# A change to a kernel

A Trainium2 kernel in raw Bass. Each change is traced through the code before it is run; then its result is given, and at the end why.

## The inputs

From the reference program:

~~~python
D_MODEL = 1024
BATCH = 1
SEQ = 256
DEPTH = 1
D_RNN = D_MODEL
N_RNN_BLOCKS = 8
RNN_BLOCK = D_RNN // N_RNN_BLOCKS
RNN_CONV_W = 4
LRU_C = 8.0
D_CONF = D_MODEL
CONF_CONV_W = 31
N_GROUPS = 4
EXPERTS_PER_GROUP = 8
N_EXPERTS = N_GROUPS * EXPERTS_PER_GROUP
TOP_K_IN_GROUP = 2
D_EXPERT = 256
RMS_EPS = 1e-6
LN_EPS = 1e-5
SPLITS = (D_RNN, 2 * D_RNN, 2 * D_RNN + D_CONF, 2 * D_RNN + 2 * D_CONF,
          2 * D_RNN + 2 * D_CONF + D_MODEL)
D_IN_PROJ = 2 * D_RNN + 2 * D_CONF + 2 * D_MODEL
kernel_name = "hawk_conformer_hmoe_block"
_drawn_inputs = setup_inputs
def setup_inputs(seed: int = 0) -> dict:
    key = jax.random.key(seed)
    ks = jax.random.split(key, 24)
    f32 = jnp.float32
    L = DEPTH
    def nrm(k, shape, scale):
        return jax.random.normal(k, shape, f32) * scale
    a0 = jax.random.uniform(ks[6], (L, D_RNN), f32, 0.9, 0.999)
    return {
        "x": jax.random.normal(ks[0], (BATCH, SEQ, D_MODEL), f32),
        "g_mix": 1.0 + nrm(ks[1], (L, D_MODEL), 0.01),
        "w_in": nrm(ks[2], (L, D_MODEL, D_IN_PROJ), D_MODEL ** -0.5),
        "rnn_conv_w": nrm(ks[3], (L, RNN_CONV_W, D_RNN), RNN_CONV_W ** -0.5),
        "rnn_conv_b": nrm(ks[4], (L, D_RNN), 0.01),
        "lru_w_r": nrm(ks[5], (L, N_RNN_BLOCKS, RNN_BLOCK, RNN_BLOCK), RNN_BLOCK ** -0.5),
        "lru_b_r": nrm(ks[7], (L, N_RNN_BLOCKS, RNN_BLOCK), 0.01),
        "lru_w_i": nrm(ks[8], (L, N_RNN_BLOCKS, RNN_BLOCK, RNN_BLOCK), RNN_BLOCK ** -0.5),
        "lru_b_i": nrm(ks[9], (L, N_RNN_BLOCKS, RNN_BLOCK), 0.01),
        "lru_a_param": jnp.log(a0) - jnp.log1p(-a0),
        "w_rnn_out": nrm(ks[10], (L, D_RNN, D_MODEL), D_RNN ** -0.5),
        "conf_conv_w": nrm(ks[11], (L, CONF_CONV_W, D_CONF), CONF_CONV_W ** -0.5),
        "conf_conv_b": nrm(ks[12], (L, D_CONF), 0.01),
        "conf_ln_g": 1.0 + nrm(ks[13], (L, D_CONF), 0.01),
        "conf_ln_b": nrm(ks[14], (L, D_CONF), 0.01),
        "w_conf_out": nrm(ks[15], (L, D_CONF, D_MODEL), D_CONF ** -0.5),
        "w_out": nrm(ks[16], (L, D_MODEL, D_MODEL), D_MODEL ** -0.5),
        "g_ffn": 1.0 + nrm(ks[17], (L, D_MODEL), 0.01),
        "w_group_router": nrm(ks[18], (L, D_MODEL, N_GROUPS), D_MODEL ** -0.5),
        "b_group_router": nrm(ks[19], (L, N_GROUPS), 0.01),
        "w_expert_router": nrm(ks[20], (L, D_MODEL, N_EXPERTS), D_MODEL ** -0.5),
        "b_expert_router": nrm(ks[21], (L, N_EXPERTS), 0.01),
        "w_gate": nrm(ks[22], (L, N_EXPERTS, D_MODEL, D_EXPERT), D_MODEL ** -0.5),
        "w_up": nrm(ks[23], (L, N_EXPERTS, D_MODEL, D_EXPERT), D_MODEL ** -0.5),
        "w_down": nrm(jax.random.fold_in(key, 99), (L, N_EXPERTS, D_EXPERT, D_MODEL), D_EXPERT ** -0.5),
        "g_final": 1.0 + nrm(jax.random.fold_in(key, 100), (D_MODEL,), 0.01),
    }
def setup_inputs(seed=0):
    import zlib
    import numpy as np
    out = dict(_drawn_inputs(seed))
    spreads = {}
    factors = {'g_mix': 12.03,
     'rnn_conv_b': 8.801,
     'lru_b_r': 36.98,
     'lru_b_i': 29.551,
     'conf_ln_g': 200.0,
     'conf_ln_b': 200.0,
     'b_group_router': 21.568,
     'b_expert_router': 64.0,
     'g_final': 181.31,
     'conf_conv_b': 8.0,
     'g_ffn': 8.0}
    for name, (base, spread) in spreads.items():
        noise = np.random.default_rng([zlib.crc32(name.encode()), seed]).standard_normal(out[name].shape)
        drawn = base * np.exp(spread * noise) if base else spread * noise
        out[name] = __import__('jax').numpy.asarray(drawn.astype(out[name].dtype))
    for name, factor in factors.items():
        out[name] = (out[name] * factor).astype(out[name].dtype)
    return out
~~~

## The kernel

This version passes the check below. Parts that the changes do not touch are left out, as marked.

~~~python
from contextlib import ExitStack
import concourse.bass as bass
from concourse import mybir
F32 = mybir.dt.float32
F32R = mybir.dt.float32r
BF16 = mybir.dt.bfloat16
I32 = mybir.dt.int32
ALU = mybir.AluOpType
ACT = mybir.ActivationFunctionType
ENG = mybir.EngineType
AX = mybir.AxisListType.X
P = 128
T = 256
TC = T // P
D = 1024
KC = D // P
CONVW = 31
RNNW = 4
LRU_C = 8.0
RMS_EPS = 1e-6
LN_EPS = 1e-5
NG = 4
NE = 32
PER_GROUP = NE // NG
FE = 256
FC = FE // P
SLOTS = 64
QUAD = 4
NQ = NE // QUAD
PANEL = 2048
PN = PANEL // KC
SEG = D // PN
NMIX = 9 * SEG
EXSLOTS = 3 * QUAD
K_CONF, K_RNN, K_GELU, K_SPLIT, K_WOUT = 0, 2 * SEG, 3 * SEG, 4 * SEG, 8 * SEG
HI_SLOT, MIX_SLOT = SEG, 2 * SEG
R_GMIX, R_RCB, R_RCW, R_BR, R_BI, R_A, R_CCB, R_LNG, R_LNB, R_GFFN, R_CCW = 0, 1, 2, 6, 7, 8, 9, 10, 11, 12, 13
NROW = R_CCW + CONVW
def bcast(ap, axis, n):
    shape = list(ap.shape)
    shape[axis] = n
    return ap.broadcast_to(shape)
def build(nc, x, g_mix, w_in, rnn_conv_w, rnn_conv_b, lru_w_r, lru_b_r, lru_w_i, lru_b_i, lru_a_param,
# ... lines 44 to 48 left out
    def sb(name, shape, dt=F32, where=None):
        return (where or stack).enter_context(nc.sbuf_tensor(name, shape, dt))
    def loop(engine, lo, hi):
        return nc.Fori(lo, hi, engines=(engine,), hint_back_edge=True)
    def sem(name):
        return stack.enter_context(nc.semaphore(name))
    with stack:
        with ExitStack() as alias:
            ring = sb("ring", [P, EXSLOTS, PANEL], F32, alias)
        ring_r = sb("ring_r", [P, EXSLOTS, PANEL], F32R)
        hres = sb("hres", [P, TC, D])
        actT = sb("actT", [P, KC, T])
        par = sb("par", [P, KC, NROW])
# ... lines 62 to 74 left out
        ssp = sb("ssp", [P, TC, SEG])
        u_hi = sb("u_hi", [P, KC, T], F32R, mixer_mem)
        u_lo = sb("u_lo", [P, KC, T], F32R, mixer_mem)
        MIXER = [("bufA", RNNW - 1), ("cpad", CONVW - 1), ("bufC", 0), ("bufG", 0), ("gateA", 0),
                 ("bufB", 0), ("bufD", 0), ("gateB", 0)]
        with ExitStack() as alias:
            bufA, cpad, bufC, bufG, gateA, bufB, bufD, gateB = (
                sb(name, [P, KC, T + pad], F32, alias) for name, pad in MIXER)
        bufA_r, cpad_r, bufC_r, bufG_r, gateA_r, _, _, _ = (
            sb(name + "_r", [P, KC, T + pad], F32R, mixer_mem) for name, pad in MIXER)
        vecs = bufB[0:NROW, 0:4, :].rearrange("p a b -> p (a b)")
        xn = bufD[:, :, :].rearrange("p (t a) b -> p t (a b)", t=TC)
# ... lines 87 to 89 left out
        lnw = sb("lnw", [P, 3, T], F32, mixer_mem)
        mixer_mem.close()
        moe_mem = stack
        xslot = sb("xslot", [P, KC, QUAD * SLOTS], F32, moe_mem)
        hn_hi = sb("hn_hi", [P, TC, D], F32R, moe_mem)
        hn_lo = sb("hn_lo", [P, TC, D], F32R, moe_mem)
        sel = sb("sel", [P, TC, QUAD * SLOTS], F32R, moe_mem)
# ... lines 97 to 109 left out
        ps = stack.enter_context(nc.psum_tensor("ps", [P, 8, 512], F32))
# ... lines 111 to 113 left out
        router_in = sem("router_in")
        gfin_in = sem("gfin_in")
        mixw_full = [sem(f"mixw_full{i}") for i in range(SEG)]
        ex_full = [sem(f"ex_full{i}") for i in range(EXSLOTS)]
        out_done = sem("out_done")
        gp_step = sem("gp_step")
        dve_step = sem("dve_step")
# ... lines 121 to 130 left out
        dve_split = sem("dve_split")
# ... lines 132 to 134 left out
        pe_chunk = sem("pe_chunk")
# ... lines 136 to 141 left out
        dve_conv = sem("dve_conv")
# ... lines 143 to 148 left out
        pe_wout = sem("pe_wout")
# ... lines 150 to 163 left out
        dve_comb = sem("dve_comb")
        dve_rankT = sem("dve_rankT")
        rounds_ready = sem("rounds_ready")
        rankq_in = sem("rankq_in")
# ... lines 168 to 173 left out
        pe_gu = sem("pe_gu")
# ... lines 175 to 180 left out
        pe_down = sem("pe_down")
# ... lines 182 to 189 left out
        def rows_by_chunk(w):
            return w.rearrange("(k p) n -> p k n", p=P)
        win_v = rows_by_chunk(w_in[0])
        tail_v = [rows_by_chunk(w[0]) for w in (w_rnn_out, w_conf_out, w_out)]
        SEG_RNN, SEG_GELU, SEG_CVAL, SEG_CGATE, SEG_GA, SEG_GB = range(6)
        def slot_kn(t, s):
            return t[:, s, :].rearrange("p (k n) -> p k n", k=KC)
        param_rows = [(R_GMIX, g_mix), (R_CCW, conf_conv_w[0]), (R_RCW, rnn_conv_w[0]), (R_RCB, rnn_conv_b),
                      (R_CCB, conf_conv_b), (R_GFFN, g_ffn),
# ... lines 199 to 203 left out
        def _(sp):
            for tc in range(TC):
                sp.dma_start(hres[:, tc, :], x_v[:, tc, :]).then_inc(x_in[tc], 16)
            for r, v in param_rows[:5]:
                sp.dma_start(vecs[r:r + v.shape[0], :], v).then_inc(vec_in, 16)
            def expert_panels(q, pair):
                for j in range(2):
                    e = q * QUAD + (2 * pair + j)
                    yield 6 * pair + 2 * j, w_gate, e
                    yield 6 * pair + 2 * j + 1, w_up, e
                for j in range(2):
                    yield 6 * pair + 4 + j, w_down, q * QUAD + (2 * pair + j)
            def load_expert(s, w, e):
                if w is w_down:
                    src = w[0, bass.ds(e, 1), :, :].rearrange("a (f p) n -> p (a f) n", p=P)
                    dst = ring[:, s, :].rearrange("p (f n) -> p f n", f=FC)
                else:
                    src = w[0, bass.ds(e, 1), :, :].rearrange("a (k p) n -> p (a k) n", p=P)
                    dst = slot_kn(ring, s)
                sp.dma_start(dst, src).then_inc(ex_full[s], 16)
            first = [p for pair in range(2) for p in expert_panels(0, pair)]
            order = [(seg, p) for p in range(SEG) for seg in (SEG_CVAL, SEG_CGATE)]
            order += [(seg, p) for seg in (SEG_RNN, SEG_GELU, SEG_GA, SEG_GB, 6, 7, 8) for p in range(SEG)]
            for k in range(NMIX):
                if k >= SEG:
                    sp.wait_ge(pe_chunk, KC + 2 * (k - SEG + 1))
                seg, p = order[k]
                if seg < 6:
                    src = win_v[:, :, seg * D + p * PN: seg * D + (p + 1) * PN]
                else:
                    src = tail_v[seg - 6][:, :, p * PN:(p + 1) * PN]
                sp.dma_start(slot_kn(ring, MIX_SLOT + k % SEG), src).then_inc(mixw_full[k % SEG], 16)
                if k >= K_RNN and k % 2 == 0 and first[0][0] < HI_SLOT:
                    load_expert(*first.pop(0))
            for s, w, e in sorted(first, key=lambda panel: panel[0]):
                if s < MIX_SLOT:
                    sp.wait_ge(pe_wout, 2 * (s - HI_SLOT + 1))
                load_expert(s, w, e)
            sp.wait_ge(dve_rankT, 1)
            for q in range(NQ):
                sp.dma_start(rank_q[:, q, :], rankT[q * QUAD:(q + 1) * QUAD, :]).then_inc(rankq_in, 16)
            sp.wait_ge(rounds_ready, 1)
            n_rounds = nc.values_load(rounds[0:1, 0:1], engines=[ENG.SP], min_val=1, max_val=4)
            with loop(ENG.SP, 1, n_rounds * NQ) as g:
                q = g % NQ
                for pair in range(2):
                    for k, (s, w, e) in enumerate(expert_panels(q, pair)):
                        if k == 0:
                            sp.wait_ge(pe_gu, (g - 1) * 2 + (pair + 1))
                        if k == 4:
                            sp.wait_ge(pe_down, (g - 1) * 2 + (pair + 2))
                        load_expert(s, w, e)
            for tc in range(TC):
                sp.wait_ge(dve_out, tc + 1)
                sp.dma_start(out_v[:, tc, :], hres[:, tc, :]).then_inc(out_done, 16)
            sp.wait_ge(out_done, 16 * TC)
        @block.gpsimd
        def _(gp):
# ... lines 262 to 268 left out
            def link(ins):
                n[0] += 1
                ins.then_inc(gp_step, 1)
                gp.wait_ge(gp_step, n[0])
# ... lines 273 to 298 left out
        def _(act):
# ... lines 300 to 313 left out
            def take_segment(seg, func, dst, before=None):
                base = KC + KC * seg
                with loop(ENG.Activation, 0, KC // 4) as i:
                    for b in range(4):
                        if before:
                            before(i * 4 + b)
                        act.wait_ge(pe_chunk, i * 4 + (base + b + 1))
                        act.activation(dst(i * 4 + b), ps[:, b, 0:T], func).then_inc(act_evac, 1)
            def take_conformer(lo, hi):
                with loop(ENG.Activation, lo, hi) as i:
                    for b in range(4):
                        act.wait_ge(pe_chunk, i * 4 + (KC + b + 1))
                        c = bass.ds(i * 2 + b % 2, 1)
                        d = cpad[:, c, CONVW - 1:] if b < 2 else gateA[:, c, :]
                        act.activation(d.rearrange("p a b -> p (a b)"), ps[:, b, 0:T],
                                       ACT.Identity if b < 2 else ACT.Sigmoid).then_inc(act_evac, 1)
            def weight_hi(n):
                act.wait_ge(mixw_full[n % SEG], 16 * ((K_SPLIT + n) // SEG + 1))
                if n >= SEG:
                    act.wait_ge(pe_chunk, KC + 2 * (K_SPLIT + n - SEG + 1))
                act.activation(ring_r[:, HI_SLOT + n % SEG, :], ring[:, MIX_SLOT + n % SEG, :], ACT.Copy
                               ).then_inc(act_whi, 1)
            def take_panel(k, func, dst, before=None):
                for m in (2 * k, 2 * k + 1):
                    c = m % KC
                    act.wait_ge(pe_chunk, KC + m + 1)
                    if before:
                        before(c)
                    act.activation(dst[:, c, 0:T], ps[:, m % 4, 0:T], func).then_inc(act_evac, 1)
            def take_ga(p):
                take_panel(K_SPLIT + p, ACT.Sigmoid, gateA, before=lambda c: act.wait_ge(dve_cmul, c + 1))
            def take_gb(p):
                take_panel(K_SPLIT + SEG + p, ACT.Sigmoid, gateB)
            def take_ya(p):
                take_panel(K_SPLIT + 2 * SEG + p, ACT.Identity, bufD)
# ... lines 349 to 361 left out
                act.activation((bufC, bufD)[w][:, c, :], ps[:, 4 + m % 4, 0:T], ACT.Sigmoid,
                               bias=par[:, c, row:row + 1]).then_inc(act_lru, 1)
            weight_hi(2)
            take_ga(0)
            act.wait_ge(dve_lsc, 1)
            act.wait_ge(act_lru, 2 * KC)
            act.wait_ge(dve_conv4, KC)
# ... lines 369 to 372 left out
                act.wait_ge(act_lru, 2 * KC + c + 1)
                act.activation(bufC[:, c, :], bufC[:, c, :], ACT.Exp, scale=lsc[:, 7, c:c + 1]
                               ).then_inc(act_lru, 1)
            weight_hi(3)
            take_ga(1)
            weight_hi(4)
            act.wait_ge(dve_lru, 1)
            act.wait_ge(act_lru, 4 * KC)
            act.activation(bufB[:, :, :], bufC[:, :, :], ACT.Square).then_inc(act_lru, 1)
            take_ga(2)
            weight_hi(5)
            act.wait_ge(dve_lru, 2)
            act.activation(bufA[:, :, 0:T], bufB[:, :, :], ACT.Sqrt, scale=-1.0).then_inc(act_lru, 1)
            take_ga(3)
            weight_hi(6)
            take_gb(0)
            act.wait_ge(dve_lru, 4)
            act.activation(bufA_r[:, :, 0:T], bufG[:, :, :], ACT.Copy).then_inc(act_split, 1)
            act.wait_ge(dve_cent, 1)
            act.activation(bufB[:, :, :], cpad[:, :, CONVW - 1:], ACT.Square).then_inc(act_sq, 1)
            weight_hi(7)
            take_gb(1)
# ... lines 395 to 408 left out
            act.wait_ge(act_silu, KC)
            act.activation(cpad_r[:, :, 0:T], bufC[:, :, :], ACT.Copy).then_inc(act_split, 1)
            weight_hi(12)
            take_ya(2)
# ... lines 413 to 421 left out
            def squares(p):
                for tc in range(TC):
                    act.wait_ge(dve_h, 2 * p + tc + 1)
                    act.activation(bufC[:, 2 * p + tc, :], hres[:, tc, p * PN:(p + 1) * PN], ACT.Square,
                                   accum_out=ssp[:, tc, p:p + 1]).then_inc(act_ssq, 1)
            def take_hT(p):
                for c in (2 * p, 2 * p + 1):
                    act.wait_ge(pe_hT, c + 1)
                    act.activation(actT[:, c, :], ps[:, c % 2, 0:T], ACT.Identity).then_inc(act_hT, 1)
# ... lines 431 to 449 left out
            def weighted_hi(pair, downs, weights):
                act.wait_ge(pe_down, downs)
                act.wait_ge(dve_ws, weights)
                act.activation(y_hi[:, :], ps[:, 6:8, :].rearrange("p a b -> p (a b)"), ACT.Copy,
                               scale=wslot[:, pair:pair + 1]).then_inc(act_yhi, 1)
# ... lines 455 to 478 left out
        def _(v):
            n = [0]
            def step(ins):
                n[0] += 1
                ins.then_inc(dve_step, 1)
                return n[0]
            def link(ins):
                v.wait_ge(dve_step, step(ins))
# ... lines 487 to 515 left out
            for c in range(KC):
                v.tensor_scalar(wrt[:, c, :], wrt[:, c, :], par[:, c, R_GFFN:R_GFFN + 1], None, ALU.mult
                                ).then_inc(dve_gw, 1)
            def conv(lo, hi, src, acc, dst, taps, w_row, b_row, before, done, halfway=None):
                per = 2 * (taps - 1)
                base = n[0] - lo * per
                with loop(ENG.DVE, lo, hi) as i:
                    before(i)
                    for k in range(taps):
                        if halfway and k == taps // 2:
                            halfway()
                        for j in range(2):
                            c = bass.ds(i * 2 + j, 1)
                            s = src[:, c, k:k + T].rearrange("p a b -> p (a b)")
                            a, d = (x(c, j).rearrange("p a b -> p (a b)") for x in (acc, dst))
                            w = par[:, c, w_row + k:w_row + k + 1].rearrange("p a b -> p (a b)")
                            if k == 0:
                                b = par[:, c, b_row:b_row + 1].rearrange("p a b -> p (a b)")
                                ins = v.tensor_scalar(a, s, w, b, ALU.mult, ALU.add)
                            else:
                                v.wait_ge(dve_step, i * per + (base + 2 * (k - 1) + j + 1))
                                ins = v.scalar_tensor_tensor(out=d if k == taps - 1 else a, in0=s, scalar=w,
                                                             in1=a, op0=ALU.mult, op1=ALU.add)
                            ins.then_inc(done if k == taps - 1 else dve_step, 1)
                n[0] += per * (hi - lo)
            def gated(i):
                v.wait_ge(act_evac, i * 4 + (KC + 4))
                for j in range(2):
                    cc = bass.ds(i * 2 + j, 1)
                    c = cpad[:, cc, CONVW - 1:].rearrange("p a b -> p (a b)")
                    v.tensor_tensor(c, c, gateA[:, cc, :].rearrange("p a b -> p (a b)"), ALU.mult
                                    ).then_inc(dve_cmul, 1)
                v.wait_ge(dve_cmul, i * 2 + 2)
            def conformer_conv(lo, hi, halfway=None):
                conv(lo, hi, cpad, lambda c, j: cacc[:, j:j + 1, :], lambda c, j: cpad[:, c, CONVW - 1:],
                     CONVW, R_CCW, R_CCB, gated, dve_conv, halfway)
            def weight_lo(n):
                v.wait_ge(act_whi, n + 1)
                v.tensor_tensor(ring_r[:, MIX_SLOT + n % SEG, :], ring[:, MIX_SLOT + n % SEG, :],
                                ring_r[:, HI_SLOT + n % SEG, :].bitcast(F32), ALU.subtract).then_inc(dve_wlo, 1)
            def operand_lo(count, lo, full, hi):
                v.wait_ge(act_split, count)
                v.tensor_tensor(lo, full, hi.bitcast(F32), ALU.subtract).then_inc(dve_split, 1)
            v.wait_ge(gp_step, 13)
            conformer_conv(0, 3)
            conv(0, KC // 2, bufA, lambda c, j: bufB[:, c, :], lambda c, j: bufB[:, c, :], RNNW, R_RCW, R_RCB,
                 lambda i: v.wait_ge(act_evac, i * 2 + (3 * KC + 2)), dve_conv4)
            operand_lo(1, u_lo[:, :, :], actT[:, :, :], u_hi[:, :, :])
            weight_lo(0)
            weight_lo(1)
            conformer_conv(3, 4, halfway=lambda: weight_lo(2))
            weight_lo(3)
            v.wait_ge(act_lru, 2 * KC)
            v.wait_ge(dve_conv4, KC)
            v.tensor_tensor(bufD[:, :, :], bufD[:, :, :], bufB[:, :, :], ALU.mult).then_inc(dve_lru, 1)
            weight_lo(4)
            v.wait_ge(act_lru, 4 * KC + 1)
            v.scalar_tensor_tensor(out=bufB[:, :, :], in0=bufB[:, :, :], scalar=1.0, in1=bufA[:, :, 0:T],
                                   op0=ALU.add, op1=ALU.mult).then_inc(dve_lru, 1)
            weight_lo(5)
            v.wait_ge(act_lru, 4 * KC + 2)
            v.tensor_tensor(bufD[:, :, :], bufD[:, :, :], bufA[:, :, 0:T], ALU.mult).then_inc(dve_lru, 1)
            v.wait_ge(dve_lru, 3)
            for c in range(KC):
# ... lines 580 to 582 left out
            v.wait_ge(act_evac, 5 * KC)
            v.tensor_tensor(bufG[:, :, :], bufG[:, :, :], bufB[:, :, :], ALU.mult).then_inc(dve_lru, 1)
            centred = cpad[:, :, CONVW - 1:]
            v.wait_ge(pe_sum, 1)
# ... lines 587 to 605 left out
            for p in range(SEG):
                weight_lo(3 * SEG + 2 + p)
                for c in (2 * p, 2 * p + 1):
                    v.wait_ge(pe_chunk, KC + 7 * KC + c + 1)
                    v.tensor_tensor(gateB[:, c, :], gateB[:, c, :], ps[:, c % 4, 0:T], ALU.mult).then_inc(dve_yb, 1)
                    v.wait_ge(dve_yb, 2 * c + 1)
                    v.tensor_tensor(gateA[:, c, :], gateA[:, c, :], gateB[:, c, :], ALU.add).then_inc(dve_yb, 1)
                for c in (2 * p, 2 * p + 1):
                    operand_lo(4 + c, gateA_r[:, c, :], gateA[:, c, :], bufA_r[:, c, 0:T])
# ... lines 615 to 627 left out
            def col(k):
                return stat[:, k:k + TC].rearrange("p (t a) -> p t a", a=1)
# ... lines 630 to 637 left out
            def first_of(dst, src, top, width, tmp):
                link(v.tensor_tensor(rt[:, tmp, :, 0:width], src, bcast(top, 2, width), ALU.is_equal))
                d = bcast(desc[:, 0:width].rearrange("p (a w) -> p a w", a=1), 1, TC)
                link(v.tensor_tensor(rt[:, tmp, :, 0:width], rt[:, tmp, :, 0:width], d, ALU.mult))
                link(v.tensor_reduce(stat[:, 14:16], rt[:, tmp, :, 0:width], AX, ALU.max))
                link(v.tensor_tensor(dst, rt[:, tmp, :, 0:width], bcast(col(14), 2, width), ALU.is_equal))
# ... lines 644 to 680 left out
            def fill_sel(q):
                for tc in range(TC):
                    ins = v.tensor_tensor(
                        sel[:, tc, :].rearrange("p (e s) -> p e s", s=SLOTS),
                        bcast(rank[:, tc, q].rearrange("p (e a) -> p e a", a=1), 2, SLOTS),
                        bcast(iota_s[:, :].rearrange("p (a s) -> p a s", a=1), 1, QUAD), ALU.is_equal)
                return ins
# ... lines 688 to 710 left out
            def weighted_lo(pair, yhis):
                v.wait_ge(act_yhi, yhis)
                v.scalar_tensor_tensor(out=y_lo[:, :], in0=ps[:, 6:8, :].rearrange("p a b -> p (a b)"),
                                       scalar=wslot[:, pair:pair + 1], in1=y_hi[:, :].bitcast(F32),
                                       op0=ALU.mult, op1=ALU.subtract).then_inc(dve_ylo, 1)
# ... lines 716 to 757 left out
        def _(pe):
# ... lines 759 to 765 left out
            for c in range(KC):
                if c >= 4:
                    pe.wait_ge(act_evac, c - 3)
                for tc in range(TC):
                    if c == 0:
                        pe.wait_ge(dve_xn, tc + 1)
                    last = pe.transpose(ps[:, c % 4, tc * P:(tc + 1) * P], xn[:, tc, c * P:(c + 1) * P],
                                        ident[:, :])
                last.then_inc(pe_chunk, 1)
            with loop(ENG.PE, 0, K_SPLIT // SEG) as s:
                for p in range(SEG):
                    pe.wait_ge(mixw_full[p], s * 16 + 16)
                    w = slot_kn(ring, MIX_SLOT + p)
                    for m in (2 * p, 2 * p + 1):
                        pe.wait_ge(act_evac, s * KC + max(KC + m - 3, KC))
                        for k in range(KC):
                            last = pe.matmul(ps[:, m % 4, 0:T], w[:, k, (m % 2) * P:(m % 2 + 1) * P],
                                             actT[:, k, :], start=(k == 0), stop=(k == KC - 1))
                        last.then_inc(pe_chunk, 1)
            pe.wait_ge(lruw_in, 32)
            for m in range(2 * KC):
# ... lines 787 to 790 left out
                    pe.wait_ge(act_lru, m - 3)
                pe.matmul(ps[:, 4 + m % 4, 0:T], lruw[:, w, c, :], bufB[:, c, :], start=True, stop=True
                          ).then_inc(pe_lru, 1)
            def split_products(dst, w_hi, w_lo, x_hi, x_lo):
                for k in range(KC):
                    pe.matmul(dst, w_hi(k), x_hi(k), start=(k == 0), stop=False)
                    pe.matmul(dst, w_hi(k), x_lo(k), start=False, stop=False)
                    last = pe.matmul(dst, w_lo(k), x_hi(k), start=False, stop=(k == KC - 1))
                return last
            def split_panel(n, x_hi, x_lo, before):
                pe.wait_ge(dve_wlo, n + 1)
                w_hi, w_lo = slot_kn(ring_r, HI_SLOT + n % SEG), slot_kn(ring_r, MIX_SLOT + n % SEG)
                for m in (2 * n, 2 * n + 1):
                    before(m)
                    cols = slice((m % 2) * P, (m % 2 + 1) * P)
                    split_products(ps[:, m % 4, 0:T], lambda k: w_hi[:, k, cols], lambda k: w_lo[:, k, cols],
                                   lambda k: x_hi[:, k, 0:T], lambda k: x_lo[:, k, 0:T]).then_inc(pe_chunk, 1)
            def channel_sums(src, bank):
                for c in range(KC):
                    last = pe.matmul(ps[:, bank, 0:T], ones[:, :], src[:, c, :], start=(c == 0), stop=(c == KC - 1))
                last.then_inc(pe_sum, 1)
            def evac_bank(m):
                pe.wait_ge(act_evac, KC + 2 * K_SPLIT + m - 3)
            pe.wait_ge(dve_split, 1)
            for n in range(2 * SEG):
                split_panel(n, u_hi, u_lo, evac_bank)
                if n == SEG - 1:
                    pe.wait_ge(dve_conv, KC)
                    channel_sums(cpad[:, :, CONVW - 1:], 4)
                if n == 2 * SEG - 2:
                    pe.wait_ge(act_sq, 1)
                    channel_sums(bufB, 5)
            pe.wait_ge(dve_split, 2)
            for n in range(2 * SEG, 3 * SEG):
                split_panel(n, bufA_r, bufG_r, evac_bank)
            pe.wait_ge(dve_split, 3)
            def yb_bank(m):
                m -= 6 * SEG
                if m < 4:
                    pe.wait_ge(act_evac, 8 * KC + m - 3)
                else:
                    pe.wait_ge(dve_yb, 2 * (m - 3) - 1)
            for n in range(3 * SEG, 4 * SEG):
                split_panel(n, cpad_r, bufC_r, yb_bank)
            def h_transposes(p):
                for c in (2 * p, 2 * p + 1):
                    if c >= 2:
                        pe.wait_ge(act_hT, c - 1)
                    for tc in range(TC):
                        pe.wait_ge(dve_h, 2 * p + tc + 1)
                        last = pe.transpose(ps[:, c % 2, tc * P:(tc + 1) * P], hres[:, tc, c * P:(c + 1) * P],
                                            ident[:, :])
                    last.then_inc(pe_hT, 1)
            def logits(p):
                for c in (2 * p, 2 * p + 1):
                    pe.wait_ge(act_hT, c + 1)
                    for tc in range(TC):
                        last = pe.matmul(ps[:, 2 + tc, 0:NG + NE], actT[:, c, tc * P:(tc + 1) * P], wrt[:, c, :],
                                         start=(c == 0), stop=(c == KC - 1))
                return last
            pe.wait_ge(dve_gw, KC)
            pe.wait_ge(dve_split, 3 + KC)
            for p in range(SEG):
                pe.wait_ge(dve_wlo, 4 * SEG + p + 1)
                w_hi, w_lo = slot_kn(ring_r, HI_SLOT + p), slot_kn(ring_r, MIX_SLOT + p)
                for tc in range(TC):
                    if p:
                        pe.wait_ge(dve_h, 2 * (p - 1) + tc + 1)
                    tok = slice(tc * P, (tc + 1) * P)
                    split_products(ps[:, 4 + tc, 0:PN], lambda k: bufA_r[:, k, tok], lambda k: gateA_r[:, k, tok],
                                   lambda k: w_hi[:, k, :], lambda k: w_lo[:, k, :]).then_inc(pe_wout, 1)
                if p >= 1:
                    h_transposes(p - 1)
                if p >= 2:
# ... lines 865 to 880 left out
            def scatter(pair, stop=False):
                for tc in range(TC):
                    for nn in range(2):
                        for y in (y_hi, y_lo):
                            last = pe.matmul(ps[:, 2 * tc + nn, :], selT[:, pair, tc * P:(tc + 1) * P],
                                             y[:, nn * 512:(nn + 1) * 512],
                                             start=False, stop=stop and y is y_lo, skip_group_check=True)
                last.then_inc(pe_scat, 1)
            pe.wait_ge(gp_step, 12)
            pe.wait_ge(dve_rankT, 1)
            for b in (0, 1, 2, 3, 6, 7):
                last = pe.matmul(ps[:, b, :], selT[:, 0, 0:P], selT[:, :, :].rearrange("p a t -> p (a t)"),
                                 start=True, stop=b >= 6, skip_group_check=True)
            last.then_inc(pe_down, 1)
            pe.wait_ge(dve_hn, TC)
            pe.wait_ge(rounds_ready, 1)
            n_rounds = nc.values_load(rounds[0:1, 0:1], engines=[ENG.PE], min_val=1, max_val=4)
            pe.wait_ge(dve_comb, 1)
            pe.wait_ge(rankq_in, 16 * NQ)
            with loop(ENG.PE, 0, n_rounds * NQ) as g:
                q = g % NQ
                pe.wait_ge(dve_sel, g + 1)
                for c in range(KC):
                    if c >= 2:
                        pe.wait_ge(act_xslot, g * KC + (c - 1))
                    for i, (part, tc) in enumerate([(a, b) for a in (hn_hi, hn_lo) for b in range(TC)]):
                        last = pe.matmul(ps[:, 4 + c % 2, 0:T], part[:, tc, c * P:(c + 1) * P],
                                         sel[:, tc, :], start=(i == 0), stop=(i == 2 * TC - 1))
                    last.then_inc(pe_gather, 1)
                for pair in range(2):
                    for s in range(6 * pair, 6 * pair + 4):
                        pe.wait_ge(ex_full[s], g * 16 + 16)
                    if pair == 0:
                        pe.wait_ge(act_xslot, g * KC + KC)
                    else:
                        pe.wait_ge(act_hidT, g * 2 + 1)
                    for k in range(KC):
                        for j in range(2):
                            s = 6 * pair + 2 * j
                            e = 2 * pair + j
                            w = ring[:, s:s + 2, k * FE:(k + 1) * FE]
                            last = pe.matmul(ps[SLOTS * j:SLOTS * (j + 1), 4, :],
                                             xslot[:, k, e * SLOTS:(e + 1) * SLOTS], w,
                                             start=(k == 0), stop=(k == KC - 1), skip_group_check=True)
                    last.then_inc(pe_gu, 1)
                    pe.wait_ge(dve_ylo, g * 2 + (pair + 1))
                    for tc in range(TC):
                        last = pe.matmul(ps[:, 6, 0:4], sel[:, tc, pair * P:(pair + 1) * P],
                                         comb_hl[:, tc, bass.ds(q * QUAD + 2 * pair, 2), :].rearrange("p a b -> p (a b)"),
# ... lines 930 to 932 left out
                        pe.wait_ge(dve_selT, g + 1)
                    scatter(1 - pair)
                    if pair == 0:
                        for a in range(2):
                            last = pe.matmul(ps[:, 5, a * T:(a + 1) * T], pair_row[:, a, :],
                                             rank_q[:, bass.ds(q, 1), :].rearrange("e a t -> e (a t)"),
                                             start=True, stop=True)
                        last.then_inc(pe_bc, 1)
                    pe.wait_ge(dve_hid, g * 2 + (pair + 1))
                    for f in range(FC):
                        last = pe.transpose(ps[:, 4, f * P:(f + 1) * P], hid[:, f * P:(f + 1) * P], ident[:, :])
                    last.then_inc(pe_hidT, 1)
                    pe.wait_ge(ex_full[6 * pair + 4], g * 16 + 16)
                    pe.wait_ge(ex_full[6 * pair + 5], g * 16 + 16)
                    pe.wait_ge(act_hidT, g * 2 + (pair + 1))
                    pe.wait_ge(dve_ws, g * 4 + (2 * pair + 3))
                    for nn in range(2):
                        for f in range(FC):
                            for j in range(2):
                                w = ring[:, 6 * pair + 4 + j, :].rearrange("p (f n) -> p f n", f=FC)
                                last = pe.matmul(ps[SLOTS * j:SLOTS * (j + 1), 6 + nn, :],
                                                 hidT[:, f, SLOTS * j:SLOTS * (j + 1)],
                                                 w[:, f, nn * 512:(nn + 1) * 512],
                                                 start=(f == 0), stop=(f == FC - 1), skip_group_check=True)
                    last.then_inc(pe_down, 1)
            pe.wait_ge(dve_ylo, n_rounds * (2 * NQ) + 1)
            scatter(1, stop=True)
_INS = ["x", "g_mix", "w_in", "rnn_conv_w", "rnn_conv_b", "lru_w_r", "lru_b_r", "lru_w_i", "lru_b_i",
        "lru_a_param", "w_rnn_out", "conf_conv_w", "conf_conv_b", "conf_ln_g", "conf_ln_b", "w_conf_out",
        "w_out", "g_ffn", "w_group_router", "b_group_router", "w_expert_router", "b_expert_router",
        "w_gate", "w_up", "w_down", "g_final"]
def kernel(**inputs):
# ... lines 965 to 969 left out
    for name in _INS:
        a = np.ascontiguousarray(inputs[name])
        arrays[f"in_{name}"] = a
        args.append(nc.dram_tensor(f"in_{name}", a.shape, mybir.dt.from_np(a.dtype), kind="ExternalInput").ap())
    shape = inputs["x"].shape
    out = nc.dram_tensor("out", shape, F32, kind="ExternalOutput").ap()
# ... lines 976 to 979 left out
~~~

## The check

Each version is built for the chip and then run in the instruction-level simulator with its race detector on. The run must end, and the outputs must be finite and agree with the reference within bounds. A version can fail by a data race, a semaphore race, a deadlock, NaN or inf, wrong values, a read of memory that it has not written, or a refusal by the build. The simulator fills memory that was never written with NaN and refuses most reads of bytes that still belong to an earlier tile.

## Change 1, to the kernel above

~~~diff
--- before.py
+++ after.py
@@ -31,7 +31,10 @@
 PN = PANEL // KC
 SEG = D // PN
 NMIX = 9 * SEG
-EXSLOTS = 3 * QUAD
+UNITS = 6
+RING = 8
+SPAN = 4
+LOW = 6
 K_CONF, K_RNN, K_GELU, K_SPLIT, K_WOUT = 0, 2 * SEG, 3 * SEG, 4 * SEG, 8 * SEG
 HI_SLOT, MIX_SLOT = SEG, 2 * SEG
 R_GMIX, R_RCB, R_RCW, R_BR, R_BI, R_A, R_CCB, R_LNG, R_LNB, R_GFFN, R_CCW = 0, 1, 2, 6, 7, 8, 9, 10, 11, 12, 13
@@ -54,8 +57,8 @@
         return stack.enter_context(nc.semaphore(name))
     with stack:
         with ExitStack() as alias:
-            ring = sb("ring", [P, EXSLOTS, PANEL], F32, alias)
-        ring_r = sb("ring_r", [P, EXSLOTS, PANEL], F32R)
+            ring = sb("ring", [P, 2 * LOW, PANEL], F32, alias)
+        ring_r = sb("ring_r", [P, 2 * LOW, PANEL], F32R)
         hres = sb("hres", [P, TC, D])
         actT = sb("actT", [P, KC, T])
         par = sb("par", [P, KC, NROW])
@@ -75,12 +78,12 @@
         ssp = sb("ssp", [P, TC, SEG])
         u_hi = sb("u_hi", [P, KC, T], F32R, mixer_mem)
         u_lo = sb("u_lo", [P, KC, T], F32R, mixer_mem)
-        MIXER = [("bufA", RNNW - 1), ("cpad", CONVW - 1), ("bufC", 0), ("bufG", 0), ("gateA", 0),
+        MIXER = [("bufG", 0), ("cpad", CONVW - 1), ("bufC", 0), ("bufA", RNNW - 1), ("gateA", 0),
                  ("bufB", 0), ("bufD", 0), ("gateB", 0)]
         with ExitStack() as alias:
-            bufA, cpad, bufC, bufG, gateA, bufB, bufD, gateB = (
+            bufG, cpad, bufC, bufA, gateA, bufB, bufD, gateB = (
                 sb(name, [P, KC, T + pad], F32, alias) for name, pad in MIXER)
-        bufA_r, cpad_r, bufC_r, bufG_r, gateA_r, _, _, _ = (
+        bufG_r, cpad_r, bufC_r, bufA_r, gateA_r, _, _, _ = (
             sb(name + "_r", [P, KC, T + pad], F32R, mixer_mem) for name, pad in MIXER)
         vecs = bufB[0:NROW, 0:4, :].rearrange("p a b -> p (a b)")
         xn = bufD[:, :, :].rearrange("p (t a) b -> p t (a b)", t=TC)
@@ -90,6 +93,7 @@
         lnw = sb("lnw", [P, 3, T], F32, mixer_mem)
         mixer_mem.close()
         moe_mem = stack
+        ring_high = sb("ring_high", [P, 2 * (RING - LOW), PANEL], F32, moe_mem)
         xslot = sb("xslot", [P, KC, QUAD * SLOTS], F32, moe_mem)
         hn_hi = sb("hn_hi", [P, TC, D], F32R, moe_mem)
         hn_lo = sb("hn_lo", [P, TC, D], F32R, moe_mem)
@@ -114,7 +118,7 @@
         router_in = sem("router_in")
         gfin_in = sem("gfin_in")
         mixw_full = [sem(f"mixw_full{i}") for i in range(SEG)]
-        ex_full = [sem(f"ex_full{i}") for i in range(EXSLOTS)]
+        ex_full = [sem(f"ex_full{i}") for i in range(RING)]
         out_done = sem("out_done")
         gp_step = sem("gp_step")
         dve_step = sem("dve_step")
@@ -192,6 +196,8 @@
         win_v = rows_by_chunk(w_in[0])
         tail_v = [rows_by_chunk(w[0]) for w in (w_rnn_out, w_conf_out, w_out)]
         SEG_RNN, SEG_GELU, SEG_CVAL, SEG_CGATE, SEG_GA, SEG_GB = range(6)
+        def unit(u):
+            return ring[:, 2 * u:2 * u + 2, :] if u < LOW else ring_high[:, 2 * (u - LOW):2 * (u - LOW) + 2, :]
         def slot_kn(t, s):
             return t[:, s, :].rearrange("p (k n) -> p k n", k=KC)
         param_rows = [(R_GMIX, g_mix), (R_CCW, conf_conv_w[0]), (R_RCW, rnn_conv_w[0]), (R_RCB, rnn_conv_b),
@@ -206,22 +212,25 @@
                 sp.dma_start(hres[:, tc, :], x_v[:, tc, :]).then_inc(x_in[tc], 16)
             for r, v in param_rows[:5]:
                 sp.dma_start(vecs[r:r + v.shape[0], :], v).then_inc(vec_in, 16)
-            def expert_panels(q, pair):
+            def load_unit(g, n):
+                pair, part = n % UNITS // 3, n % 3
+                dst = unit(n % RING)
                 for j in range(2):
-                    e = q * QUAD + (2 * pair + j)
-                    yield 6 * pair + 2 * j, w_gate, e
-                    yield 6 * pair + 2 * j + 1, w_up, e
-                for j in range(2):
-                    yield 6 * pair + 4 + j, w_down, q * QUAD + (2 * pair + j)
-            def load_expert(s, w, e):
-                if w is w_down:
-                    src = w[0, bass.ds(e, 1), :, :].rearrange("a (f p) n -> p (a f) n", p=P)
-                    dst = ring[:, s, :].rearrange("p (f n) -> p f n", f=FC)
+                    if part < 2:
+                        w, e = (w_gate, w_up)[j], g % NQ * QUAD + (2 * pair + part)
+                        src = w[0, bass.ds(e, 1), :, :].rearrange("a (k p) n -> p (a k) n", p=P)
+                        d = slot_kn(dst, j)
+                    else:
+                        e = g % NQ * QUAD + (2 * pair + j)
+                        src = w_down[0, bass.ds(e, 1), :, :].rearrange("a (f p) n -> p (a f) n", p=P)
+                        d = dst[:, j, :].rearrange("p (f n) -> p f n", f=FC)
+                    sp.dma_start(d, src).then_inc(ex_full[n % RING], 16)
+            def place_free(g, n):
+                pair, part = (n - RING) % UNITS // 3, (n - RING) % 3
+                if part < 2:
+                    sp.wait_ge(pe_gu, g * 2 + (pair + 1))
                 else:
-                    src = w[0, bass.ds(e, 1), :, :].rearrange("a (k p) n -> p (a k) n", p=P)
-                    dst = slot_kn(ring, s)
-                sp.dma_start(dst, src).then_inc(ex_full[s], 16)
-            first = [p for pair in range(2) for p in expert_panels(0, pair)]
+                    sp.wait_ge(pe_down, g * 2 + (pair + 2))
             order = [(seg, p) for p in range(SEG) for seg in (SEG_CVAL, SEG_CGATE)]
             order += [(seg, p) for seg in (SEG_RNN, SEG_GELU, SEG_GA, SEG_GB, 6, 7, 8) for p in range(SEG)]
             for k in range(NMIX):
@@ -233,26 +242,26 @@
                 else:
                     src = tail_v[seg - 6][:, :, p * PN:(p + 1) * PN]
                 sp.dma_start(slot_kn(ring, MIX_SLOT + k % SEG), src).then_inc(mixw_full[k % SEG], 16)
-                if k >= K_RNN and k % 2 == 0 and first[0][0] < HI_SLOT:
-                    load_expert(*first.pop(0))
-            for s, w, e in sorted(first, key=lambda panel: panel[0]):
-                if s < MIX_SLOT:
-                    sp.wait_ge(pe_wout, 2 * (s - HI_SLOT + 1))
-                load_expert(s, w, e)
+                if k in (K_RNN, K_RNN + SEG // 2):
+                    load_unit(0, (k - K_RNN) // 2)
+            sp.wait_ge(pe_chunk, KC + 8 * KC)
+            for n in range(LOW, RING):
+                load_unit(n // UNITS, n)
+            for n in range(HI_SLOT // 2, LOW):
+                sp.wait_ge(pe_wout, 2 * ((2 * n + 1) % SEG + 1))
+                load_unit(n // UNITS, n)
             sp.wait_ge(dve_rankT, 1)
             for q in range(NQ):
                 sp.dma_start(rank_q[:, q, :], rankT[q * QUAD:(q + 1) * QUAD, :]).then_inc(rankq_in, 16)
+            for n in range(RING, SPAN * UNITS):
+                place_free((n - RING) // UNITS, n)
+                load_unit(n // UNITS, n)
             sp.wait_ge(rounds_ready, 1)
             n_rounds = nc.values_load(rounds[0:1, 0:1], engines=[ENG.SP], min_val=1, max_val=4)
-            with loop(ENG.SP, 1, n_rounds * NQ) as g:
-                q = g % NQ
-                for pair in range(2):
-                    for k, (s, w, e) in enumerate(expert_panels(q, pair)):
-                        if k == 0:
-                            sp.wait_ge(pe_gu, (g - 1) * 2 + (pair + 1))
-                        if k == 4:
-                            sp.wait_ge(pe_down, (g - 1) * 2 + (pair + 2))
-                        load_expert(s, w, e)
+            with loop(ENG.SP, 1, n_rounds * (NQ // SPAN)) as i:
+                for n in range(SPAN * UNITS):
+                    place_free(i * SPAN + (n - RING) // UNITS, n + SPAN * UNITS)
+                    load_unit(i * SPAN + n // UNITS, n)
             for tc in range(TC):
                 sp.wait_ge(dve_out, tc + 1)
                 sp.dma_start(out_v[:, tc, :], hres[:, tc, :]).then_inc(out_done, 16)
@@ -362,6 +371,7 @@
                 act.activation((bufC, bufD)[w][:, c, :], ps[:, 4 + m % 4, 0:T], ACT.Sigmoid,
                                bias=par[:, c, row:row + 1]).then_inc(act_lru, 1)
             weight_hi(2)
+            weight_hi(3)
             take_ga(0)
             act.wait_ge(dve_lsc, 1)
             act.wait_ge(act_lru, 2 * KC)
@@ -373,7 +383,6 @@
                 act.wait_ge(act_lru, 2 * KC + c + 1)
                 act.activation(bufC[:, c, :], bufC[:, c, :], ACT.Exp, scale=lsc[:, 7, c:c + 1]
                                ).then_inc(act_lru, 1)
-            weight_hi(3)
             take_ga(1)
             weight_hi(4)
             act.wait_ge(dve_lru, 1)
@@ -516,14 +525,14 @@
             for c in range(KC):
                 v.tensor_scalar(wrt[:, c, :], wrt[:, c, :], par[:, c, R_GFFN:R_GFFN + 1], None, ALU.mult
                                 ).then_inc(dve_gw, 1)
-            def conv(lo, hi, src, acc, dst, taps, w_row, b_row, before, done, halfway=None):
+            def conv(lo, hi, src, acc, dst, taps, w_row, b_row, before, done, between={}):
                 per = 2 * (taps - 1)
                 base = n[0] - lo * per
                 with loop(ENG.DVE, lo, hi) as i:
                     before(i)
                     for k in range(taps):
-                        if halfway and k == taps // 2:
-                            halfway()
+                        if k in between:
+                            between[k]()
                         for j in range(2):
                             c = bass.ds(i * 2 + j, 1)
                             s = src[:, c, k:k + T].rearrange("p a b -> p (a b)")
@@ -546,9 +555,9 @@
                     v.tensor_tensor(c, c, gateA[:, cc, :].rearrange("p a b -> p (a b)"), ALU.mult
                                     ).then_inc(dve_cmul, 1)
                 v.wait_ge(dve_cmul, i * 2 + 2)
-            def conformer_conv(lo, hi, halfway=None):
+            def conformer_conv(lo, hi, between={}):
                 conv(lo, hi, cpad, lambda c, j: cacc[:, j:j + 1, :], lambda c, j: cpad[:, c, CONVW - 1:],
-                     CONVW, R_CCW, R_CCB, gated, dve_conv, halfway)
+                     CONVW, R_CCW, R_CCB, gated, dve_conv, between)
             def weight_lo(n):
                 v.wait_ge(act_whi, n + 1)
                 v.tensor_tensor(ring_r[:, MIX_SLOT + n % SEG, :], ring[:, MIX_SLOT + n % SEG, :],
@@ -563,12 +572,11 @@
             operand_lo(1, u_lo[:, :, :], actT[:, :, :], u_hi[:, :, :])
             weight_lo(0)
             weight_lo(1)
-            conformer_conv(3, 4, halfway=lambda: weight_lo(2))
-            weight_lo(3)
+            conformer_conv(3, 4, between={8: lambda: weight_lo(2), 20: lambda: weight_lo(3)})
+            weight_lo(4)
             v.wait_ge(act_lru, 2 * KC)
             v.wait_ge(dve_conv4, KC)
             v.tensor_tensor(bufD[:, :, :], bufD[:, :, :], bufB[:, :, :], ALU.mult).then_inc(dve_lru, 1)
-            weight_lo(4)
             v.wait_ge(act_lru, 4 * KC + 1)
             v.scalar_tensor_tensor(out=bufB[:, :, :], in0=bufB[:, :, :], scalar=1.0, in1=bufA[:, :, 0:T],
                                    op0=ALU.add, op1=ALU.mult).then_inc(dve_lru, 1)
@@ -791,8 +799,10 @@
                     pe.wait_ge(act_lru, m - 3)
                 pe.matmul(ps[:, 4 + m % 4, 0:T], lruw[:, w, c, :], bufB[:, c, :], start=True, stop=True
                           ).then_inc(pe_lru, 1)
-            def split_products(dst, w_hi, w_lo, x_hi, x_lo):
+            def split_products(dst, w_hi, w_lo, x_hi, x_lo, before=None):
                 for k in range(KC):
+                    if before:
+                        before(k)
                     pe.matmul(dst, w_hi(k), x_hi(k), start=(k == 0), stop=False)
                     pe.matmul(dst, w_hi(k), x_lo(k), start=False, stop=False)
                     last = pe.matmul(dst, w_lo(k), x_hi(k), start=False, stop=(k == KC - 1))
@@ -814,7 +824,7 @@
             pe.wait_ge(dve_split, 1)
             for n in range(2 * SEG):
                 split_panel(n, u_hi, u_lo, evac_bank)
-                if n == SEG - 1:
+                if n == SEG:
                     pe.wait_ge(dve_conv, KC)
                     channel_sums(cpad[:, :, CONVW - 1:], 4)
                 if n == 2 * SEG - 2:
@@ -849,7 +859,6 @@
                                          start=(c == 0), stop=(c == KC - 1))
                 return last
             pe.wait_ge(dve_gw, KC)
-            pe.wait_ge(dve_split, 3 + KC)
             for p in range(SEG):
                 pe.wait_ge(dve_wlo, 4 * SEG + p + 1)
                 w_hi, w_lo = slot_kn(ring_r, HI_SLOT + p), slot_kn(ring_r, MIX_SLOT + p)
@@ -858,7 +867,9 @@
                         pe.wait_ge(dve_h, 2 * (p - 1) + tc + 1)
                     tok = slice(tc * P, (tc + 1) * P)
                     split_products(ps[:, 4 + tc, 0:PN], lambda k: bufA_r[:, k, tok], lambda k: gateA_r[:, k, tok],
-                                   lambda k: w_hi[:, k, :], lambda k: w_lo[:, k, :]).then_inc(pe_wout, 1)
+                                   lambda k: w_hi[:, k, :], lambda k: w_lo[:, k, :],
+                                   before=(lambda k: pe.wait_ge(dve_split, 3 + k + 1)) if p == tc == 0 else None
+                                   ).then_inc(pe_wout, 1)
                 if p >= 1:
                     h_transposes(p - 1)
                 if p >= 2:
@@ -895,10 +906,13 @@
             pe.wait_ge(dve_hn, TC)
             pe.wait_ge(rounds_ready, 1)
             n_rounds = nc.values_load(rounds[0:1, 0:1], engines=[ENG.PE], min_val=1, max_val=4)
-            pe.wait_ge(dve_comb, 1)
-            pe.wait_ge(rankq_in, 16 * NQ)
-            with loop(ENG.PE, 0, n_rounds * NQ) as g:
+            def mixture_step(i, u):
+                g = i * SPAN + u
                 q = g % NQ
+                def wait_unit(n):
+                    n += u * UNITS
+                    pe.wait_ge(ex_full[n % RING], i * (32 * SPAN * UNITS // RING) + 32 * (n // RING + 1))
+                    return unit(n % RING)
                 pe.wait_ge(dve_sel, g + 1)
                 for c in range(KC):
                     if c >= 2:
@@ -908,21 +922,21 @@
                                          sel[:, tc, :], start=(i == 0), stop=(i == 2 * TC - 1))
                     last.then_inc(pe_gather, 1)
                 for pair in range(2):
-                    for s in range(6 * pair, 6 * pair + 4):
-                        pe.wait_ge(ex_full[s], g * 16 + 16)
+                    gate_up = [wait_unit(3 * pair + j) for j in range(2)]
                     if pair == 0:
                         pe.wait_ge(act_xslot, g * KC + KC)
                     else:
                         pe.wait_ge(act_hidT, g * 2 + 1)
                     for k in range(KC):
                         for j in range(2):
-                            s = 6 * pair + 2 * j
                             e = 2 * pair + j
-                            w = ring[:, s:s + 2, k * FE:(k + 1) * FE]
+                            w = gate_up[j][:, :, k * FE:(k + 1) * FE]
                             last = pe.matmul(ps[SLOTS * j:SLOTS * (j + 1), 4, :],
                                              xslot[:, k, e * SLOTS:(e + 1) * SLOTS], w,
                                              start=(k == 0), stop=(k == KC - 1), skip_group_check=True)
                     last.then_inc(pe_gu, 1)
+                    if pair == 0:
+                        pe.wait_ge(dve_comb, 1)
                     pe.wait_ge(dve_ylo, g * 2 + (pair + 1))
                     for tc in range(TC):
                         last = pe.matmul(ps[:, 6, 0:4], sel[:, tc, pair * P:(pair + 1) * P],
@@ -933,6 +947,7 @@
                         pe.wait_ge(dve_selT, g + 1)
                     scatter(1 - pair)
                     if pair == 0:
+                        pe.wait_ge(rankq_in, 16 * NQ)
                         for a in range(2):
                             last = pe.matmul(ps[:, 5, a * T:(a + 1) * T], pair_row[:, a, :],
                                              rank_q[:, bass.ds(q, 1), :].rearrange("e a t -> e (a t)"),
@@ -942,19 +957,21 @@
                     for f in range(FC):
                         last = pe.transpose(ps[:, 4, f * P:(f + 1) * P], hid[:, f * P:(f + 1) * P], ident[:, :])
                     last.then_inc(pe_hidT, 1)
-                    pe.wait_ge(ex_full[6 * pair + 4], g * 16 + 16)
-                    pe.wait_ge(ex_full[6 * pair + 5], g * 16 + 16)
+                    down = wait_unit(3 * pair + 2)
                     pe.wait_ge(act_hidT, g * 2 + (pair + 1))
                     pe.wait_ge(dve_ws, g * 4 + (2 * pair + 3))
                     for nn in range(2):
                         for f in range(FC):
                             for j in range(2):
-                                w = ring[:, 6 * pair + 4 + j, :].rearrange("p (f n) -> p f n", f=FC)
+                                w = down[:, j, :].rearrange("p (f n) -> p f n", f=FC)
                                 last = pe.matmul(ps[SLOTS * j:SLOTS * (j + 1), 6 + nn, :],
                                                  hidT[:, f, SLOTS * j:SLOTS * (j + 1)],
                                                  w[:, f, nn * 512:(nn + 1) * 512],
                                                  start=(f == 0), stop=(f == FC - 1), skip_group_check=True)
                     last.then_inc(pe_down, 1)
+            with loop(ENG.PE, 0, n_rounds * (NQ // SPAN)) as i:
+                for u in range(SPAN):
+                    mixture_step(i, u)
             pe.wait_ge(dve_ylo, n_rounds * (2 * NQ) + 1)
             scatter(1, stop=True)
 _INS = ["x", "g_mix", "w_in", "rnn_conv_w", "rnn_conv_b", "lru_w_r", "lru_b_r", "lru_w_i", "lru_b_i",
~~~

### Trace

1. Hunks in order.
- Constants: `EXSLOTS` becomes `UNITS=6, RING=8, SPAN=4, LOW=6`.
- Ring: `2 * LOW` = 12 panels, as before. MIXER swaps `bufA` and `bufG`. New `ring_high` has 4 panels (32 KiB) at the head of `moe_mem`.
- `ex_full` shrinks to 8 semaphores; `unit(u)` is new.
- SP: `load_unit`, `place_free`, new preloads, a peel for n=8..23, and a loop from 1 to `n_rounds * 2`.
- ACT: `weight_hi(3)` moves before `take_ga(0)`.
- DVE: `between` replaces `halfway`; `weight_lo(3)` moves into the conv; `weight_lo(4)` moves ahead of the bufD product.
- PE: `channel_sums` moves from n=3 to n=4. The `dve_split` wait becomes one per k. The expert loop body becomes `mixture_step(i, u)` with `wait_unit`. The `dve_comb` and `rankq_in` waits move into the body.

2. Constants. KC=8, PN=256, SEG=4, K_RNN=8, K_SPLIT=16, NMIX=36. HI slots are 4..7 and MIX slots 8..11. Units 0,1 are slots 0..3, units 2,3 the HI slots, units 4,5 the MIX slots, and units 6,7 `ring_high`.

3. Does `ring_high` overwrite live mixer bytes? If `u_hi` heads the freed region (lines 62 to 74 are partly hidden), 32768 bytes cover u_hi and u_lo (16384), bufG (8192), and 8192 of cpad's 9152. SP waits `pe_chunk, KC + 8 * KC` = 72. PE increments are 8 transposes, 32 for the plain panels and 32 for the 16 split panels, total 72. The last split panels read `cpad_r` and `bufC_r`; bufG_r and u were read earlier. The later w_out products read `bufA_r` and `gateA_r`, both past 32 KiB after the swap. The ACT and DVE writers of those regions precede PE through `dve_split`. Closed by `sp.wait_ge(pe_chunk, KC + 8 * KC)`, under that layout.

4. Shifted tiles. xslot, hn_hi, hn_lo and sel now start 32 KiB later, over bufC, bufA and gateA. Normalised rows need the whole of hres, hence `pe_wout` 8 and the squares, so bufA_r reads should be over. The writers of xslot, hn_hi and hn_lo and the calls of `fill_sel` are in lines left out, so nothing is concluded beyond that.

5. Preloads over mixer slots. For n=2 the wait is `2 * ((2 * n + 1) % SEG + 1)` = 4, for n=3 it is 8, for n=4 it is 4, and for n=5 it is 8. Slots 4,5 and 8,9 serve w_out panels p=0,1, done at `pe_wout` 4. Slots 6,7 and 10,11 are done at 8. Correct.

6. Refill arithmetic. n=8 waits on occupant 0: g=0, part 0, `pe_gu` 1. n=10 waits on occupant 2: a down unit, `pe_down` 2, where the warm-up gave 1. n=23 waits on occupant 15: g=2, pair 1, `pe_gu` 6. In the loop at i=1, n=0, the floor of (0-8)/6 is -2, so g=2, and (24-8)=16 gives pair 1, part 1: `pe_gu` 6. Correct. Each fill adds 32 to its `ex_full`, and 24 units over 8 places give 96 per trip. The intended formula matches that.

7. Moved weight splits. `weight_hi(3)` needs mix panel 19, loaded once `pe_chunk` reaches 40, which the plain panels give. DVE's `weight_lo(3)` at tap 20 needs `act_whi` 4, given before any later ACT wait. `weight_lo(4)` waits for `act_whi` 5, which follows `take_ga(1)`. The visible ACT lines before that need `dve_lsc`, `dve_conv4`, `dve_cmul` and PE panel 1, and none needs `dve_lru` 1; lines 369 to 372 are hidden. No visible cycle. `channel_sums` at n=4 waits `dve_conv` 8, given by the conv ahead of `weight_lo(4)`.

8. Per-k waits in w_out. For p=tc=0, k waits `dve_split` 4+k. DVE's c-th `operand_lo` makes the count 4+c in order, and it waited on the ACT half. Later tc and p follow k=7 on PE. Good.

9. Moved `dve_comb` and `rankq_in`. comb_hl is first read by the matmul into `ps[:, 6, 0:4]`, after the `dve_comb` wait. rank_q is read by the pair_row matmuls, directly after `rankq_in`. Both hold.

10. Which `i` does `wait_unit` use? The parameter is `def mixture_step(i, u)`. Inside the function the gather keeps its loop `for i, (part, tc) in enumerate([(a, b) for a in (hn_hi, hn_lo) for b in range(TC)])`, with `start=(i == 0), stop=(i == 2 * TC - 1)`. In the old code the dynamic variable was `g`, so `i` was free. Now this `for` rebinds the local `i` of `mixture_step`, and `wait_unit` is a closure over that same local.

11. First trip, u=0. `g = i * SPAN + u` and `q` are computed before the gather, so they are right. After the gather, `i` is the Python integer 3, since the list has four entries. Then `gate_up = [wait_unit(3 * pair + j) for j in range(2)]` calls `wait_unit(0)`: `ex_full[0]` must reach 3 * 96 + 32 * 1 = 320.

12. What can `ex_full[0]` reach? SP's `load_unit(0, 0)` gives two DMAs, 32 in all. The next fill of place 0 is n=8, behind `place_free(0, 8)`, which waits for `pe_gu` 1. `pe_gu` is incremented only by the gate/up matmuls after this very PE wait. So `ex_full[0]` stays at 32, PE waits for 320, and SP waits for `pe_gu` 1. Nothing else increments either semaphore in the printed lines. ACT and DVE then starve as well. No value of `n_rounds` changes this.

13. Could the closure capture the dynamic register instead? It could if `wait_unit` had bound `i` as a default argument or been evaluated before the gather. It is called after, and its body reads `i * (32 * SPAN * UNITS // RING)` at call time. The build sees only an integer constant wait, which is legal.

14. Weighing. The riskiest new memory access is the `ring_high` DMA over mixer memory, closed by the wait at 72. The rebound `i` is certain on every schedule and stops PE at the first gate/up of step 0. The forecast is a deadlock: PE waits on `ex_full[0]` for 320 while SP waits on `pe_gu`.

Verdict before the run: it deadlocks (chance of passing: 3 in 100).

### Result

The version deadlocked.

~~~text
DeadlockException: Deadlock detected!
simulate(): machine quiescent with 10 timeline(s) still parked — deadlock:
  Core 0: PE waits for SP, SP waits for PE.
  The program has branches, so an instruction said to be still to come may never run.
  Core 0: PE is stuck at I-4137 (EventSemaphore, just before kernel.py:934): ex_full0 (Sem110) is 32 and must be >= 320. SP I-158 (DMACopy, kernel.py:227) would add 16, but SP is stuck at it; 9 more instructions would add to it.
  Core 0: SP is stuck at I-158 (DMACopy, kernel.py:227): pe_gu (Sem174) is 0 and must be >= 1. PE I-4156 (Matmult, kernel.py:934) would add 1, but comes 17 instructions after I-4137, where PE is stuck; 7 more instructions would add to it.
  Core 0: ACT is stuck at I-981 (Activation, kernel.py:472): pe_gu (Sem174) is 0 and must be >= 1. PE I-4156 (Matmult, kernel.py:934) would add 1, but comes 17 instructions after I-4137, where PE is stuck; 7 more instructions would add to it.
  Core 0: PL is stuck at I-4904 (EventSemaphore, just after kernel.py:303): barrier_Pool_Activation_PE_DVE_SP_gather (Sem96) is 0 and must be >= 4. SP I-4901 (Drain, just after kernel.py:267) wo
~~~

## Trying a fix

Steps 10 to 12 found this fault: the gather's `for i` rebinds the parameter of `mixture_step`, so `ex_full0` is awaited at 3 * 96 + 32 = 320 while it stands at 32, and SP waits for `pe_gu` 1. The repair must leave the name that `wait_unit` reads to the trip number; renaming the inner index does.

~~~diff
--- before.py
+++ after.py
@@ -918,7 +918,7 @@
                     if c >= 2:
                         pe.wait_ge(act_xslot, g * KC + (c - 1))
-                    for i, (part, tc) in enumerate([(a, b) for a in (hn_hi, hn_lo) for b in range(TC)]):
+                    for t, (part, tc) in enumerate([(a, b) for a in (hn_hi, hn_lo) for b in range(TC)]):
                         last = pe.matmul(ps[:, 4 + c % 2, 0:T], part[:, tc, c * P:(c + 1) * P],
-                                         sel[:, tc, :], start=(i == 0), stop=(i == 2 * TC - 1))
+                                         sel[:, tc, :], start=(t == 0), stop=(t == 2 * TC - 1))
                     last.then_inc(pe_gather, 1)
                 for pair in range(2):
~~~

With `t` in the gather, `wait_unit` reads the trip: unit 0 of the first trip waits for 32, and each later trip adds 96, as three fills of a place do. The start and stop flags keep their values, and no space or semaphore count changes. The remaining risk is a fault that the early stop hid: the refill waits beyond the first unit, or a left-out line of ACT or DVE. The recounted refill arithmetic makes that unlikely. Chance of passing: 86 in 100.

The patched version passed the check.

The patched version passes the check, so the early stop hid no other fault that the check can find; it was not run on a chip. The patch cures the fault: `i` stays the trip index up to each `wait_unit` call. It gives up nothing of the change and adds no wait. Renaming the parameter of `mixture_step` and its uses in `g` and `wait_unit` would serve equally.

## Why change 1 failed

The deciding rule is Python's late binding of a closure variable, read from the code: `wait_unit` takes the value that `i` holds when it is called. Before the change the gather also had `for i`, but the dynamic variable was `g` and no later wait used `i`. A chip would hang too (not run): the Trainium skill's page on debugging hangs lists unsatisfiable semaphore waits as a cause.

The trace in hindsight. The trace's forecast was right, and steps 10 to 12 decided it. Step 4 is incomplete: "over bufC, bufA and gateA" omits, on the assumed layout, cpad's last 960 bytes under the start of xslot (32768 to 33728) and bufB's first 992 bytes under the end of sel (58400 to 59392). Steps 3, 4 and 7 leaned on left-out lines. The patched version keeps `ring_high`, the reload waits, the moved splits and the moved `dve_comb` and `rankq_in` waits, so the simulator objects to none of them; that settles nothing about the chip.

To carry over. When a loop body is turned into a function with a nested helper, check that every variable the helper captures is not rebound, for example by an inner `for`, before the helper is called, and evaluate the first semaphore wait with the value it then holds.
